# A change to a kernel

A Trainium2 kernel in raw Bass. Each change is traced through the code before it is run; then its result is given, and at the end why.

## The inputs

From the reference program:

~~~python
D_MODEL = 1024
BATCH = 1
SEQ = 256
DEPTH = 1
LRU_WIDTH = 512
LRU_BLOCKS = 8
LRU_BD = LRU_WIDTH // LRU_BLOCKS
LRU_C = 8.0
CONV_W = 4
DIFF_HEADS = 4
DIFF_HD = 64
DIFF_QBLK = 128
SWA_HEADS = 8
SWA_KV_HEADS = 2
SWA_GROUP = SWA_HEADS // SWA_KV_HEADS
SWA_HD = 64
WINDOW = 128
SWA_BLK = WINDOW
N_BRANCHES = 3
BRANCH_WIDTH = 512
REL_BUCKETS = 32
REL_MAX_DIST = 128
N_ATTN_HEADS = DIFF_HEADS + SWA_HEADS
N_EXPERTS = 32
TOP_K = 4
D_FF = 1024
SWIGLU_LIMIT = 7.0
SWIGLU_ALPHA = 1.702
MOE_BLK = 128
NORM_EPS = 1e-6
NEG_INF = -1e30
IN_SPLITS = (LRU_WIDTH, LRU_WIDTH,
             DIFF_HEADS * 2 * DIFF_HD, DIFF_HEADS * 2 * DIFF_HD, DIFF_HEADS * 2 * DIFF_HD,
             SWA_HEADS * SWA_HD, SWA_KV_HEADS * SWA_HD, SWA_KV_HEADS * SWA_HD,
             N_BRANCHES * D_MODEL)
IN_WIDTH = sum(IN_SPLITS)
MEM_LEN = 256
SSM_WIDTH = 512
SSM_GROUP = 16
SSM_GROUPS = SSM_WIDTH // SSM_GROUP
SSM_STATE = 64
DSA_HEADS = 8
DSA_HEAD_DIM = 64
IDX_HEADS = 4
IDX_DIM = 64
def setup_inputs(seed=0):
    out = dict(first_inputs(seed))
    for name, value in second_inputs(seed + 1).items():
        if name != "x":
            out[name + "_2"] = value
    return out
def setup_inputs(seed=0):
    import zlib
    import numpy as np
    out = dict(_drawn_inputs(seed))
    spreads = {}
    factors = {'norm_mix': 3.009,
     'lru_ba': 8.0,
     'lru_bx': 8.0,
     'diff_qnorm': 3.5,
     'diff_knorm': 8.0,
     'diff_subln': 3.221,
     'swa_qnorm': 6.079,
     'swa_knorm': 4.982,
     'swa_sinks': 5.72,
     'b1': 4.225,
     'b2': 5.015,
     'g_mem_2': 8.0,
     'lam_re_2': 200.0,
     'c_re_2': 175.616,
     'g_q_2': 30.292,
     'g_k_2': 28.281,
     'g_qm_2': 8.0,
     'g_km_2': 8.0,
     'b_expert_2': 34.092,
     'lam_im_2': 64.0,
     'log_dt_2': 64.0,
     'b_re_2': 64.0,
     'b_im_2': 64.0,
     'c_im_2': 64.0,
     'w_glu_2': 4.536,
     'g_ffn_2': 6.79,
     'b_group_2': 8.0}
    for name, (base, spread) in spreads.items():
        noise = np.random.default_rng([zlib.crc32(name.encode()), seed]).standard_normal(out[name].shape)
        drawn = base * np.exp(spread * noise) if base else spread * noise
        out[name] = jnp.asarray(drawn.astype(out[name].dtype))
    for name, factor in factors.items():
        out[name] = (out[name] * factor).astype(out[name].dtype)
    return out
~~~

## The kernel

This version passes the check below. Parts that the changes do not touch are left out, as marked.

~~~python
import math
from contextlib import ExitStack
import numpy as np
import concourse.bass as bass
from concourse import mybir
ALU = mybir.AluOpType
ACT = mybir.ActivationFunctionType
F32 = mybir.dt.float32
I32 = mybir.dt.int32
AX = mybir.AxisListType.X
NSLOT = 6
SLOT = 4096
NEG = -1.0e30
LOW = -3.0e38
NE = 32
D = 1024
class Line:
    def __init__(self, sem, chained):
        self.sem, self.chained, self.items, self.count, self.pending = sem, chained, [], 0, []
    def do(self, fn, *after, inc=True):
        waits = [w for w in list(after) + self.pending if w is not None]
        self.pending = []
        if self.chained and self.count:
            waits.append((self.sem, self.count))
        self.items.append((fn, waits, self.sem if inc else None, 1))
        if inc:
            self.count += 1
        return (self.sem, self.count)
    def dma(self, fn, sem_count, *after):
        waits = [w for w in list(after) + self.pending if w is not None]
        self.pending = []
# ... lines 32 to 51 stand in the diff
def bc(ap, axis, shape):
    return ap.unsqueeze(axis).to_broadcast(shape)
def two_blocks(nc, a, out):
    ctx = ExitStack()
    with ctx:
        sem = lambda name: ctx.enter_context(nc.semaphore(name))
        T = Line(sem("s_pe"), False)
        S = Line(sem("s_act"), True)
        V = Line(sem("s_dve"), True)
# ... lines 61 to 72 stand in the diff
            n = int(np.prod(shape))
            v = ar[:, off:off + n] if part is None else ar[part[0]:part[1], off:off + n]
            if len(shape) == 2:
                v = v.rearrange("p (a b) -> p a b", a=shape[0])
            elif len(shape) == 3:
                v = v.rearrange("p (a b c) -> p a b c", a=shape[0], b=shape[1])
            return v
        bank_at = [0]
        def bank():
            b = banks[bank_at[0] % 8]
            bank_at[0] += 1
            return b
        def group(b, outap, pairs, *after):
            for i, (l, r) in enumerate(pairs):
                w = (list(after) + b.free) if i == 0 else []
                tok = T.do(lambda e, o=outap, l=l, r=r, st=(i == 0), sp=(i == len(pairs) - 1):
                           e.matmul(o, l, r, start=st, stop=sp), *w, inc=(i == len(pairs) - 1))
            b.free = []
            return tok
        def turn(b, outap, inap, idt, *after):
            tok = T.do(lambda e: e.transpose(outap, inap, idt), *after, *b.free)
            b.free = []
            return tok
        def phase():
            marks = [l.now() for l in (T, S, V, G)]
            for l in (T, S, V, G):
                l.pending += [m for m in marks if m is not None]
        w_at = [0]
        def weights(src, *shape):
            i = w_at[0] % NSLOT
            w_at[0] += 1
            n = int(np.prod(shape))
            dst = ring[:, i * SLOT:i * SLOT + n]
            if len(shape) == 2:
                dst = dst.rearrange("p (a b) -> p a b", a=shape[0])
            elif len(shape) == 3:
                dst = dst.rearrange("p (a b c) -> p a b c", a=shape[0], b=shape[1])
            tok = Q.dma(lambda e: e.dma_start(dst, src), slots[i], slot_free[i])
            return dst, tok, i
        misc_at = [0]
        def load(dst, src, *after, line=None, group_=None):
            if group_ is None:
                group_ = misc[misc_at[0] % len(misc)]
                misc_at[0] += 1
            return (line or Q).dma(lambda e: e.dma_start(dst, src), group_, *after)
        def act(o, i, f, *after, bias=None, scale=None, acc=None):
            kw = {}
            if bias is not None:
                kw["bias"] = bias
            if scale is not None:
                kw["scale"] = scale
            if acc is not None:
                kw["accum_out"] = acc
            return S.do(lambda e: e.activation(o, i, f, **kw), *after)
        def ts(o, i, s1, s2, op0, op1, *after, line=V):
            return line.do(lambda e: e.tensor_scalar(o, i, s1, s2, op0, op1) if s2 is not None
                           else e.tensor_scalar(o, i, s1, None, op0), *after)
        def tt(o, x, y, op, *after, line=V):
            return line.do(lambda e: e.tensor_tensor(o, x, y, op), *after)
        def stt(o, x, s, y, op0, op1, *after):
            return V.do(lambda e: e.scalar_tensor_tensor(out=o, in0=x, scalar=s, in1=y, op0=op0, op1=op1), *after)
        def copy(o, i, *after):
            return V.do(lambda e: e.tensor_copy(o, i), *after)
        def red(o, i, op, *after):
            return V.do(lambda e: e.tensor_reduce(o, i, AX, op), *after)
        def recip(o, i, *after):
            return V.do(lambda e: e.reciprocal(o, i), *after)
        def fill(o, v, *after, line=V):
            return line.do(lambda e: e.memset(o, v), *after)
# ... lines 142 to 153 stand in the diff
        YV = V_(Y, 2, 1024)
        GM, GF = V_(GR, 1024), V_(GR + 1024, 1024)
        VC = V_(VCo, 128)
        col_at = [COL]
        def cols(*shape):
            n = int(np.prod(shape))
            o = col_at[0]
            col_at[0] += n
            assert col_at[0] <= COL + 736
            return V_(o, *shape)
        def rms_cols(src, junk, width, eps, *after):
            n = src.shape[1]
            ss, r = cols(n), cols(n)
            for i in range(n):
                t = act(junk[:, i, :], src[:, i, :], ACT.Square, *after, acc=ss[:, i:i + 1])
# ... lines 169 to 175 stand in the diff
        at = {}
        row = [0]
        def vec(name, src, n, width=128, dup=False):
            at[name] = row[0]
            for h in range(2 if dup else 1):
                t = load(V_(M0, 128, part=(row[0], row[0] + n))[:, h * width:(h + 1) * width], src, group_=vr_sem)
            row[0] += n
            return t
        z = fill(VR, 0.0)
        Q.pending.append(z)
# ... lines 186 to 203 left out
        for nm, k in (("dqn", "diff_qnorm"), ("dkn", "diff_knorm"), ("sqn", "swa_qnorm"), ("skn", "swa_knorm")):
            vr_tok = vec(nm, a[k][0:1, :], 1, 64, dup=True)
        assert row[0] <= 128
        bsem = [sem("s_b"), 0]
        b_router, lamv, sinks = cols(32), cols(4, 64), cols(8)
        load(b_router, a["b_router"][0:1, :].partition_broadcast(128), group_=bsem)
        load(lamv, a["diff_lambda"][0:1].partition_broadcast(128), group_=bsem)
        load(sinks, a["swa_sinks"][0:1, :].partition_broadcast(128), group_=bsem)
        rel = V_(M0 + 128, 12, part=(0, 32))
        load(rel, a["rel_bias"], group_=bsem)
        bg = V_(M0 + 256, 2, 1024, part=(0, 1))
        load(bg, a["b_ada"][0:1, :].rearrange("o (s d) -> o s d", s=6)[:, 2:6:3, :], group_=bsem)
        load(V_(B2o, 1024, part=(0, 32)), a["b2"][0], group_=bsem)
        b1r = V_(M0 + 2304, 2, 256)
        b_tok = load(b1r, a["b1"][0].rearrange("e (c q) -> (e c) q", q=256)
                     .rearrange("(t r) q -> r t q", t=2), group_=bsem)
        b = bank()
        t = turn(b, b.t[:, 0:128], VR, ident, vr_tok, c_tok)
# ... lines 222 to 234 stand in the diff
        cc_tok = tt(cc, vcol("c", 0, 8), sc_, ALU.mult, t)
        CB = V_(M0 + 3072, 8, 128)
        cb_tok = copy(CB, bc(cc, 2, [128, 8, 128]))
        mod = cols(2, 16)
        for part in range(6):
            for half in range(2):
                w, wt, wi = weights(a["w_ada"][0].rearrange("(k p) n -> p k n", p=128)
                                    [:, :, part * 1024 + half * 512:part * 1024 + half * 512 + 512], 8, 512)
                b = bank()
                if part in (2, 5):
                    g = GM if part == 2 else GF
                    pairs = [(CB[:, k, :], w[:, k, :]) for k in range(8)]
                    pairs.append((ones[0:1, :], bg[:, part // 3, half * 512:half * 512 + 512]))
                    t = group(b, b.t[:, :], pairs, wt, cb_tok, b_tok, c_tok)
                    b.free = [copy(g[:, half * 512:half * 512 + 512], b.t[:, :], t)]
                else:
# ... lines 251 to 254 left out
                    nm = "b_ada0" if part < 3 else "b_ada3"
# ... lines 256 to 258 left out
        for A, nm, p in ((A1, "norm_mix", 0), (A2, "norm_ffn", 1)):
# ... lines 260 to 264 left out
        b.free = [t]
        gsem = [sem("s_g"), 0]
        g_w = load(gd, gs, t, group_=gsem)
# ... lines 268 to 270 left out
        r_tok = load(R, bass.AP(gd.tensor, 0, [[1, 128], [384, 12], [1, 256]]), g_w, *[l.now() for l in (T, V, S)],
                     group_=gsem)
# ... lines 273 to 286 left out
        def proj_T(w_dram, c0, dst, hT, h_tok):
            w, wt, wi = weights(w_dram[:, :, c0:c0 + 512], 8, 512)
# ... lines 289 to 294 left out
        def proj_t(w_dram, c0, n, hT, h_tok, sink):
            w, wt, wi = weights(w_dram[:, :, c0:c0 + n], 8, n)
# ... lines 297 to 337 left out
        def soft_pair(scores, nk, scale, sink, mask, *after):
            u = unit[0] % 2
            unit[0] += 1
            P = pbuf[u]
            st = small[:, 64 + 16 * u:80 + 16 * u]
# ... lines 343 to 377 left out
        def heads(qT, kT, vtok, oT, nkeys, scale, sink_of, mask_of, bias_of, kv_of, k_at, *after):
            for tb in range(2):
                nk = nkeys(tb)
# ... lines 381 to 447 left out
        kpn = lambda w: w.rearrange("(k p) n -> p k n", p=128)
# ... lines 449 to 460 left out
        wsem = [sem("s_wa"), 0]
        for W, nm in ((WA, "lru_wa"), (WX, "lru_wx")):
            for hf in range(2):
                wa_tok = load(W[64 * hf:64 * hf + 64, :, 64 * hf:64 * hf + 64],
                              a[nm][0].rearrange("(c h) i j -> h i c j", h=2)[hf], z, group_=wsem)
# ... lines 466 to 476 left out
        sp = cols(4)
# ... lines 478 to 527 left out
        for tb in range(2):
            kc = 1 + tb
            nk = 128 * kc
            for h in range(4):
                sc = []
                for i in range(2):
                    lo = 64 * i
                    sc.append([(QT[lo:lo + 64, h, tb * 128:tb * 128 + 128], KT[lo:lo + 64, h, 0:nk]),
                               (j8, R[:, h, 256 - nk:256])])
                u, P, st = soft_pair(sc, nk, 0.125, None, None, qk, r_tok)
# ... lines 538 to 556 left out
        for tb in range(2):
# ... lines 558 to 570 left out
        x1 = merge(w_in, 3328, lambda n: wb[n].rearrange("(k p) n -> p k n", p=128), kpn(a["w_out"][0]),
                   [XRC, ODT, OST], HV, None, GM)
        phase()
        def router(wr_src, ncol, dst_bias, h_tok):
            W = V_(M0 + 13000, 8, ncol)
            rt = load(W, wr_src)
            L = V_(M0 + 12800, 2, ncol)
            b = bank()
            for tb in range(2):
                t = group(b, b.t[:, tb * 64:tb * 64 + ncol],
                          [(HV[:, k, tb * 128:tb * 128 + 128], W[:, k, :]) for k in range(8)], rt, h_tok)
            ps = b.t[:, 0:128].rearrange("p (b n) -> p b n", b=2)[:, :, 0:ncol]
            b.free = [tt(L, ps, bc(dst_bias, 1, [128, 2, ncol]), ALU.add, t)]
# ... lines 584 to 589 stand in the diff
        fill(E, LOW)
        copy(E[:, :, 0:32], L)
        for tb in range(2):
            top, nm4 = V_(M0 + 12200 + 16 * tb, 8), V_(M0 + 12240 + 2 * tb, 1)
            V.do(lambda e, tb=tb, top=top: e.max(top, E[:, tb, :]))
            ts(nm4, top[:, 0:1], -1.0, None, ALU.mult, None)
            t = act(CMB[:, tb, :], E[:, tb, 0:32], ACT.Exp, V.now(), bias=nm4)
            fill(top[:, 4:8], LOW)
            R2 = V_(M0 + 12300, 40)
            V.do(lambda e, tb=tb, top=top, R2=R2: e.match_replace(R2, top, E[:, tb, :], LOW))
            tt(R2, R2, E[:, tb, :], ALU.not_equal)
            tt(CMB[:, tb, :], CMB[:, tb, :], R2[:, 0:32], ALU.mult, t)
            sm = V_(M0 + 12250 + 2 * tb, 1)
            red(sm, CMB[:, tb, :], ALU.add)
            recip(sm, sm)
            cmb_tok = ts(CMB[:, tb, :], CMB[:, tb, :], sm, None, ALU.mult, None)
        CT = V_(M0 + 12400, 256, part=(0, 32))
        b = bank()
        for tb in range(2):
            t = turn(b, b.t[0:32, tb * 128:tb * 128 + 128], CMB[:, tb, :], ident, cmb_tok)
        ct_tok = copy(CT, b.t[0:32, 0:256], t)
        b.free = [ct_tok]
        for tb in range(2):
            for half in range(2):
                b = bank()
# ... lines 615 to 659 stand in the diff
        phase()
        col_at[0] = COL + 400
        h3 = normed(XV, XNV, HV, vcol("g_mix", 0, 8), None, V.now())
        phase()
        w_in2 = kpn(a["w_in_2"][0])
# ... lines 665 to 686 left out
        KMT, QMT = V_(S0 + 2048, 4, 256), V_(S0 + 3072, 4, 256)
# ... lines 688 to 692 left out
        for tb in range(2):
            for pr in range(2):
                sc = [[(QMT[:, 2 * pr + i, tb * 128:tb * 128 + 128], KMT[:, 2 * pr + i, :])] for i in range(2)]
                u, P, st = soft_pair(sc, 256, 128.0 ** -0.5, None, None, qk)
# ... lines 697 to 700 left out
                for i in range(2):
                    h = 2 * pr + i
                    p = group(b, b.t[:, i * 128:i * 128 + 128],
                              [(VM[:, c, h * 128:h * 128 + 128], ptbuf[u][:, 2 * i + c, :]) for c in range(2)], t)
                pt_free[u] = [p]
                b.free = [copy(OM[:, 2 * pr:2 * pr + 2, tb * 128:tb * 128 + 128],
                               b.t[:, 0:256].rearrange("p (i q) -> p i q", i=2), p)]
        phase()
        psem = [sem("s_pos"), 0]
        POS, PI_, INV = V_(GR, 2), V_(GR + 4, 2), V_(GR + 8, 32)
        PR, PRI = V_(GR + 64, 256), V_(GR + 320, 256)
        GQ, GK = V_(GR + 576, 64), V_(GR + 640, 64)
        free = [l.now() for l in (T, V, S, G)]
# ... lines 714 to 720 stand in the diff
        tt(own, pr2, bc(ident, 1, [128, 2, 128]), ALU.mult)
        red(POS, own, ALU.add)
        TWO_PI = 2.0 * math.pi
        C1 = 6.28125
        C2 = float(np.float32(TWO_PI - C1) // np.float32(2.0 ** -21) * np.float32(2.0 ** -21))
        C3 = TWO_PI - C1 - C2
        MAGIC = 12582912.0
        def sincos(ang, k, sn, cs):
            ts(k, ang, 1.0 / TWO_PI, None, ALU.mult, None)
            ts(k, k, MAGIC, None, ALU.add, None)
            ts(k, k, MAGIC, None, ALU.subtract, None)
# ... lines 732 to 739 left out
        for tb in range(2):
# ... lines 741 to 743 left out
        def rope(src, n):
            for tb in range(2):
                s4 = src[:, tb, :].rearrange("p (h w) -> p h w", w=64)
                lo, hi = s4[:, :, 0:32], s4[:, :, 32:64]
# ... lines 748 to 766 left out
        for src, dst in ((K2, KD), (KI, KID)):
# ... lines 768 to 776 left out
        MSK = V_(S0 + 2560, 2, 256)
        SCR, RL, VAL = V_(S0 + 3072, 256), V_(S0 + 3328, 2, 256), V_(S0 + 3840, 256)
        for tb in range(2):
            M = MSK[:, tb, :]
# ... lines 781 to 814 left out
        ssem = [sem("s_ssm"), 0]
        free = [l.now() for l in (T, V, S, G)]
        lr = V_(GR, 128, part=(0, 16))
        li = V_(GR + 128, 128, part=(0, 16))
        load(lr, a["lam_re_2"][0].rearrange("(j q) p -> j (q p)", q=2), *free, group_=ssem)
        load(li, a["lam_im_2"][0].rearrange("(j q) p -> j (q p)", q=2), group_=ssem)
        DT = V_(GR + 256, 16)
        DT2 = V_(XN, 16, 2)
        load(V_(XN, 32), a["log_dt_2"][0:1, :].partition_broadcast(128), group_=ssem)
        BR, BI = V_(S0, 16, 16), V_(S0 + 256, 16, 16)
        load(BR, a["b_re_2"][0].rearrange("(j q) p h -> (q p) j h", q=2), group_=ssem)
        load(BI, a["b_im_2"][0].rearrange("(j q) p h -> (q p) j h", q=2), group_=ssem)
        CR, CI = V_(S0 + 512, 4, 128), V_(S0 + 1024, 4, 128)
        z = fill(V_(S0 + 512, 1024), 0.0)
        for C, nm in ((CR, "c_re_2"), (CI, "c_im_2")):
            for aa in range(4):
                for hf in range(2):
                    p0 = 32 * aa + 16 * hf
                    src = a[nm][0].rearrange("(c g) h p -> g h c p", c=4)[2 * aa + hf]
                    s_tok = load(C[p0:p0 + 16, :, 64 * hf:64 * hf + 64], src, z, group_=ssem)
# ... lines 835 to 840 left out
        b.free = [copy(LI, b.t[:, 16:32])]
# ... lines 842 to 887 left out
        CT_, ST_ = V_(XN, 4, 256), V_(XN + 1024, 4, 256)
# ... lines 889 to 893 left out
        for c in range(4):
# ... lines 895 to 900 left out
            while n < 256:
                n2 = n + 1 if n == 1 else n
                if n > 1:
                    pc, ps_ = T1, T2
                    c0, s0 = CT_[:, :, n - 1:n], ST_[:, :, n - 1:n]
                    c1, s1 = CT_[:, :, 1:2], ST_[:, :, 1:2]
# ... lines 907 to 961 left out
        w, wt, wi = weights(a["w_glu_2"][0].rearrange("(k p) n -> p k n", p=128), 4, 512)
# ... lines 963 to 966 left out
        slot_free[wi] = t
# ... lines 968 to 976 left out
        h4 = normed(XV, XNV, HV, vcol("g_ffn", 0, 8), None, V.now())
        phase()
        esem = [sem("s_e"), 0]
        B36 = V_(GR, 36)
        load(B36[:, 0:4], a["b_group_2"][0:1, :].partition_broadcast(128), V.now(), group_=esem)
        be = load(B36[:, 4:36], a["b_expert_2"][0:1].rearrange("o g e -> o (g e)").partition_broadcast(128),
                  group_=esem)
        W36 = V_(M0 + 13000, 8, 36)
        rsem = [sem("s_r"), 0]
        load(W36[:, :, 0:4], kpn(a["w_group_2"][0]), V.now(), T.now(), group_=rsem)
        rt = load(W36[:, :, 4:36], kpn(a["w_expert_2"][0]), group_=rsem)
        L = V_(M0 + 12800, 2, 36)
        b = bank()
        for tb in range(2):
            t = group(b, b.t[:, tb * 64:tb * 64 + 36],
                      [(HV[:, k, tb * 128:tb * 128 + 128], W36[:, k, :]) for k in range(8)], rt, h4)
        ps = b.t[:, 0:128].rearrange("p (b n) -> p b n", b=2)[:, :, 0:36]
        b.free = [tt(L, ps, bc(B36, 1, [128, 2, 36]), ALU.add, t, be)]
        CMB = V_(GR + 64, 2, 32)
        for tb in range(2):
            c0 = M0 + 12000
            E16, R16, T8 = V_(c0, 16), V_(c0 + 16, 16), V_(c0 + 32, 8)
            nm, gs_, gg = V_(c0 + 40, 1), V_(c0 + 41, 1), V_(c0 + 42, 1)
# ... lines 1000 to 1012 left out
            g48 = bc(R16[:, 0:4], 2, [128, 4, 8])
            tt(e48, L[:, tb, 4:36].rearrange("p (g e) -> p g e", g=4), g48, ALU.mult)
            ts(R16[:, 0:4], R16[:, 0:4], -1.0, -NEG, ALU.add, ALU.mult)
            tt(e48, e48, g48, ALU.add)
            V.do(lambda e: e.max(T8, E40))
            ts(nm, T8[:, 0:1], -1.0, None, ALU.mult, None)
            t = act(EX, E40[:, 0:32], ACT.Exp, V.now(), bias=nm)
            fill(T8[:, 2:8], LOW)
            V.do(lambda e: e.match_replace(R40, T8, E40, LOW))
            tt(R40, R40, E40, ALU.not_equal)
            tt(EX, EX, R40[:, 0:32], ALU.mult, t)
            red(gs_, EX, ALU.add)
# ... lines 1025 to 1047 stand in the diff
        block = ctx.enter_context(nc.Block())
        @block.sync
        def _(e):
            Q.emit(e)
        @block.tensor
        def _(e):
            T.emit(e)
        @block.vector
        def _(e):
            V.emit(e)
        @block.scalar
        def _(e):
            S.emit(e)
        @block.gpsimd
# ... lines 1062 to 1068 stand in the diff
    d = 255 - np.arange(384)
    dd = np.maximum(d, 0)
    lr = np.log(np.maximum(dd, 1).astype(np.float32) / np.float32(16)) / np.float32(math.log(8.0))
    bucket = np.where(dd < 16, dd, np.minimum(16 + (lr * 16).astype(np.int32), 31))
    for i in range(384):
        if d[i] >= 0:
            c[bucket[i], 384 + i] = 1.0
# ... lines 1076 to 1082 stand in the diff
        "swa_sinks", "rel_bias", "w_branch", "w_out", "w_router", "b_router", "w1", "b1", "w2", "b2", "mem_2",
        "positions_2", "g_mix_2", "g_mem_2", "w_in_2", "lam_re_2", "lam_im_2", "log_dt_2", "b_re_2", "b_im_2",
        "c_re_2", "c_im_2", "d_skip_2", "w_glu_2", "g_q_2", "g_k_2", "g_qm_2", "g_km_2", "w_mem_kv_2", "w_up_ssm_2",
        "w_up_dsa_2", "w_up_mem_2", "w_out_2", "g_ffn_2", "w_group_2", "b_group_2", "w_expert_2", "b_expert_2",
        "w_gate_2", "w_up_2", "w_down_2"]
def kernel(**inputs):
# ... lines 1089 to 1092 left out
    inputs = dict(inputs)
    inputs["consts"] = constants()
# ... lines 1095 to 1102 left out
~~~

## The check

Each version is built for the chip and then run in the instruction-level simulator with its race detector on. The run must end, and the outputs must be finite and agree with the reference within bounds. A version can fail by a data race, a semaphore race, a deadlock, NaN or inf, wrong values, a read of memory that it has not written, or a refusal by the build. The simulator fills memory that was never written with NaN and refuses most reads of bytes that still belong to an earlier tile.

## Change 1, to the kernel above

~~~diff
--- before.py
+++ after.py
@@ -32,20 +32,52 @@
         sem_count[1] += 16
         self.items.append((fn, waits, sem_count[0], 16))
         return (sem_count[0], sem_count[1])
+    def wide(self, flag, *after):
+        self.items.append(("wide", list(after), flag, []))
+        self.outer, self.items = self.items, self.items[-1][3]
+    def narrow(self):
+        self.items = self.outer
     def now(self):
         return (self.sem, self.count) if self.count else None
-    def emit(self, eng):
-        seen = {}
-        for fn, waits, sem, n in self.items:
+    def emit(self, eng, seen=None, width=None):
+        seen = {} if seen is None else seen
+        for item in self.items if width is None else width[1]:
+            if item[0] == "wide":
+                _, waits, flag, body = item
+                for s, v in waits:
+                    if seen.get(id(s), 0) < v:
+                        eng.wait_ge(s, v)
+                        seen[id(s)] = v
+                val = eng.value_load(flag)
+                before = dict(seen)
+                with eng.If(val > 64):
+                    self.emit(eng, dict(before), (128, body))
+                with eng.Else():
+                    self.emit(eng, seen, (64, body))
+                continue
+            if item[0] == "region":
+                _, waits, flag, sub = item
+                for s, v in waits:
+                    if seen.get(id(s), 0) < v:
+                        eng.wait_ge(s, v)
+                        seen[id(s)] = v
+                val = eng.value_load(flag)
+                with eng.If(val > 0):
+                    sub.emit(eng, dict(seen))
+                continue
+            fn, waits, sem, n = item
             for s, v in waits:
                 if seen.get(id(s), 0) < v:
                     eng.wait_ge(s, v)
                     seen[id(s)] = v
             if fn is None:
                 continue
-            ins = fn(eng)
+            ins = fn(eng) if width is None or not isinstance(fn, Sized) else fn.at(eng, width[0])
             if sem is not None:
                 ins.then_inc(sem, n)
+class Sized:
+    def __init__(self, at):
+        self.at = at
 class Bank:
     def __init__(self, t):
         self.t, self.free = t, []
@@ -61,12 +93,12 @@
         G = Line(sem("s_pool"), True)
         Q = Line(None, False)
         ring = ctx.enter_context(nc.sbuf_tensor("ring", [128, NSLOT * SLOT], F32))
-        ar = ctx.enter_context(nc.sbuf_tensor("ar", [128, 28400], F32))
-        small = ctx.enter_context(nc.sbuf_tensor("small", [128, 160], F32))
+        ar = ctx.enter_context(nc.sbuf_tensor("ar", [128, 28480], F32))
+        small = ctx.enter_context(nc.sbuf_tensor("small", [128, 128], F32))
         banks = [Bank(ctx.enter_context(nc.psum_tensor(f"ps{i}", [128, 512], F32))) for i in range(8)]
         slots = [[sem(f"s_w{i}"), 0] for i in range(NSLOT)]
         slot_free = [None] * NSLOT
-        misc = [[sem(f"s_m{i}"), 0] for i in range(24)]
+        misc = [[sem(f"s_m{i}"), 0] for i in range(8)]
         s_out = [sem("s_out"), 0]
         gd = nc.dram_tensor("bias_rows", (12, 384), F32).ap()
         def V_(off, *shape, part=None):
@@ -142,12 +174,12 @@
         X, XN, HT, Y, GR = 0, 2048, 4096, 6144, 8192
         CST = 10240
         OHM = CST + 384
-        VCo = OHM + 768
+        VCo = OHM + 1024
         B1C = VCo + 128
         B2o = B1C + 512
         COL = B2o + 1024
         M0 = COL + 768
-        assert M0 + 14400 <= 28400, M0
+        assert M0 + 14400 <= 28480, M0
         ident, j8, ones = (V_(CST + 128 * i, 128) for i in range(3))
         XV, XNV = V_(X, 2, 1024), V_(XN, 2, 1024)
         HV = V_(HT, 8, 256)
@@ -169,7 +201,7 @@
             ts(ss, ss, 1.0 / width, eps, ALU.mult, ALU.add, t)
             t = act(ss, ss, ACT.Sqrt, V.now())
             return r, recip(r, ss, t)
-        c_tok = load(V_(CST, 1024 + 128), a["consts"][:, 0:1152])
+        c_tok = load(V_(CST, 1152 + 256), a["consts"][:, 0:1408])
         VR = V_(M0, 128)
         load_x = load(XV, a["x"][0].rearrange("(b p) d -> p b d", p=128))
         vr_sem = [sem("s_vr"), 0]
@@ -222,13 +254,15 @@
         vc_tok = copy(VC, b.t[:, 0:128], t)
         b.free = [vc_tok]
         vcol = lambda name, i=0, n=1: VC[:, at[name] + i:at[name] + i + n]
-        b1c = V_(B1C, 2, 256)
+        b1c = V_(B1C, 256, 2)
         b = bank()
         for par in range(2):
             for tb in range(2):
                 t = turn(b, b.t[:, par * 256 + tb * 128:par * 256 + tb * 128 + 128], b1r[:, tb, par:256:2], ident,
                          b_tok, c_tok)
-        b.free = [copy(V_(B1C, 512), b.t[:, :], t)]
+        for par in range(2):
+            b.free = [copy(b1c[:, :, par], b.t[:, par * 256:par * 256 + 256], t)]
+        iota, upper = V_(OHM + 768, 128), V_(OHM + 896, 128)
         sc_ = cols(8)
         cc = cols(8)
         t = act(sc_, vcol("c", 0, 8), ACT.Sigmoid, vc_tok)
@@ -584,6 +618,125 @@
             return L
         h2 = normed(XV, XNV, HV, A2, mod[:, 1, 0:8], V.now())
         phase()
+        RK, CO_, CNI = V_(M0 + 13312, 2, 32), V_(M0 + 13376, 2, 32), V_(M0 + 13440, 32)
+        FLG = V_(M0 + 13472, 2)
+        def ranks(cmb, cap, *after):
+            sel = V_(M0 + 13504, 2, 32)
+            ts(sel, cmb, 0.0, None, ALU.not_equal, None, *after)
+            t = V.now()
+            b = bank()
+            group(b, b.t[:, 0:32], [(upper, sel[:, 0, :])], t)
+            group(b, b.t[:, 32:64], [(upper, sel[:, 1, :]), (ones, sel[:, 0, :])])
+            p = group(b, b.t[:, 64:96], [(ones, sel[:, 0, :]), (ones, sel[:, 1, :])])
+            rk = b.t[:, 0:64].rearrange("p (b n) -> p b n", b=2)
+            ts(CO_, rk, float(cap), None, ALU.is_ge, None, p)
+            tt(CO_, CO_, cmb, ALU.mult)
+            stt(RK, rk, 1.0, sel, ALU.add, ALU.mult)
+            ts(RK, RK, -1.0, None, ALU.add, None)
+            copy(CNI.bitcast(I32), b.t[:, 64:96])
+            red(FLG[:, 0:1], b.t[:, 64:96], ALU.max)
+            b.free = [V.now()]
+            ts(FLG[:, 1:2], FLG[:, 0:1], float(cap), None, ALU.is_gt, None)
+            return copy(FLG[:, 0:1].bitcast(I32), FLG[:, 1:2])
+        def rows_again(dst, hT, t):
+            for k in range(0, 8, 2):
+                b = bank()
+                for i in range(2):
+                    for tb in range(2):
+                        p = turn(b, b.t[:, (2 * i + tb) * 128:(2 * i + tb) * 128 + 128],
+                                 hT[:, k + i, tb * 128:tb * 128 + 128], ident, t)
+                q = copy(dst[:, :, k * 128:k * 128 + 256].rearrange("p b (i d) -> p i b d", i=2),
+                         b.t[:, :].rearrange("p (i b d) -> p i b d", i=2, b=2), p)
+                b.free = [q]
+            return q
+        HGB = [V_(M0 + 1024 * i, 8, 128) for i in range(2)]
+        ATB = [V_(M0 + 2048 + 1024 * i, 8, 128) for i in range(2)]
+        YTB, YGB = V_(M0 + 4096, 8, 128), V_(M0 + 5120, 1024)
+        SB = [V_(M0 + 6144 + 256 * i, 2, 128) for i in range(2)]
+        SWB = V_(M0 + 6656, 2, 128)
+        SWT = [V_(M0 + 6912 + 256 * i, 256) for i in range(2)]
+        TM = [V_(M0 + 7424 + 768 * i, 768) for i in range(2)]
+        def gather(u, parts, state):
+            S_ = SB[u % 2]
+            for tb in range(2):
+                for e, c0, n in parts:
+                    ts(S_[:, tb, c0:c0 + n], iota[:, 0:n], RK[:, tb, e:e + 1], None, ALU.is_equal, None,
+                       state.get(("g", u - 2)))
+                    t = ts(SWB[:, tb, c0:c0 + n], iota[:, 0:n], RK[:, tb, e:e + 1], cmb_of[0][:, tb, e:e + 1],
+                           ALU.is_equal, ALU.mult, state.get(("w", u - 1)))
+            b = bank()
+            for tb in range(2):
+                p = turn(b, b.t[:, tb * 128:tb * 128 + 128], SWB[:, tb, :], ident, t)
+            state[("w", u)] = p
+            state[("swt", u)] = act(SWT[u % 2], b.t[:, 0:256], ACT.Copy, p, state.get(("sc", u - 2)))
+            b.free = [state[("swt", u)]]
+            for h in range(2):
+                b = bank()
+                for k in range(4):
+                    d0 = (4 * h + k) * 128
+                    p = group(b, b.t[:, k * 128:k * 128 + 128],
+                              [(XNV[:, tb, d0:d0 + 128], S_[:, tb, :]) for tb in range(2)], t, hm_tok[0])
+                q = act(HGB[u % 2][:, 4 * h:4 * h + 4, :], b.t[:, :].rearrange("p (k s) -> p k s", k=4), ACT.Copy, p,
+                        state.get(("l1", u - 2)))
+                b.free = [q]
+            state[("g", u)] = p
+            state[("hg", u)] = q
+        def turn_y(u, state):
+            for h in range(2):
+                b = bank()
+                for k in range(4):
+                    p = turn(b, b.t[:, k * 128:k * 128 + 128], YTB[:, 4 * h + k, :], ident, state[("yt", u)])
+                q = act(YGB[:, h * 512:h * 512 + 512], b.t[:, :], ACT.Copy, p, state.get(("sc", u - 1)))
+                b.free = [q]
+            state[("ty", u)] = p
+            state[("yg", u)] = q
+        def spread(u, state):
+            for tb in range(2):
+                for h in range(2):
+                    b = bank()
+                    p = group(b, b.t[:, :], [(SWT[u % 2][:, tb * 128:tb * 128 + 128], YGB[:, h * 512:h * 512 + 512])],
+                              state[("yg", u)], state[("swt", u)])
+                    o = YV[:, tb, h * 512:h * 512 + 512]
+                    b.free = [tt(o, b.t[:, :], o, ALU.add, p)]
+            state[("sc", u)] = p
+        hm_tok, cmb_of = [None], [None]
+        def sized_group(b, lo, pairs, *after):
+            for i, (l, r) in enumerate(pairs):
+                w = (list(after) + b.free) if i == 0 else []
+                tok = T.do(Sized(lambda e, n, o=b.t, l=l, r=r, st=(i == 0), sp=(i == len(pairs) - 1):
+                                 e.matmul(o[:, lo:lo + n], l, r[:, 0:n], start=st, stop=sp)), *w,
+                           inc=(i == len(pairs) - 1))
+            b.free = []
+            return tok
+        def regions(flag, flag_tok, body):
+            nonlocal T, S, V, G, Q, slots, slot_free, w_at
+            phase()
+            outer = (T, S, V, G, Q, slots, slot_free, w_at)
+            kept = [l.pending for l in (T, S, V, G)]
+            marks = [m for m in (l.now() for l in (T, S, V, G)) if m is not None]
+            inner = []
+            for l, nm in ((T, "t"), (S, "s"), (V, "v"), (G, "g"), (Q, "q")):
+                k = Line(None if nm == "q" else sem(f"r{nm}{len(made)}"), l.chained)
+                k.pending = list(marks)
+                l.items.append(("region", [flag_tok], flag, k))
+                inner.append(k)
+            made.append(1)
+            T, S, V, G, Q = inner
+            slots = [[sem(f"rw{i}_{len(made)}"), 0] for i in range(NSLOT)]
+            slot_free = [None] * NSLOT
+            w_at = [0]
+            for b in banks:
+                b.free = []
+            body()
+            last = [m for m in (l.now() for l in (T, S, V, G)) if m is not None]
+            for l in inner:
+                l.items.append((None, last, None, 0))
+            T, S, V, G, Q, slots, slot_free, w_at = outer
+            for l, k in zip((T, S, V, G), kept):
+                l.pending = k
+            for b in banks:
+                b.free = []
+        made = []
         L = router(kpn(a["w_router"][0]), 32, b_router, h2)
         E = V_(M0 + 12000, 2, 40)
         CMB = cols(2, 32)
@@ -615,45 +768,115 @@
                 t = group(b, b.t[:, :], [(CT[:, tb * 128:tb * 128 + 128],
                                           V_(B2o, 1024, part=(0, 32))[:, half * 512:half * 512 + 512])], ct_tok)
                 b.free = [copy(YV[:, tb, half * 512:half * 512 + 512], b.t[:, :], t)]
+        cmb_of[0] = CMB
+        flag_tok = ranks(CMB, 128, cmb_tok)
+        hm_tok[0] = rows_again(XNV, HV, h2)
+        for b in banks:
+            z = fill(b.t[:, :], 0.0, *b.free)
+            b.free = [z]
+        st1 = {}
+        l1 = [None] * 8
+        def units1():
+            for u in range(NE + 1):
+                if u < NE:
+                    gather(u, [(u, 0, 128)], st1)
+                    w1 = kpn(a["w1"][0, u])
+                    flag = CNI.bitcast(I32)[0:1, u:u + 1]
+                for half in range(2):
+                    if u < NE:
+                        T.wide(flag, flag_tok)
+                        for s in (2 * half, 2 * half + 1):
+                            w, wt, wi = weights(w1[:, :, s * 512:s * 512 + 512], 8, 512)
+                            b = bank()
+                            for f in range(2):
+                                for par in range(2):
+                                    t = sized_group(b, (2 * f + par) * 128,
+                                                    [(w[:, k, f * 256 + par:f * 256 + 256:2], HGB[u % 2][:, k, :])
+                                                     for k in range(8)], wt, st1[("hg", u)])
+                            l1[s] = (b, t)
+                            slot_free[wi] = t
+                        T.narrow()
+                        st1[("l1", u)] = t
+                        for s in (2 * half, 2 * half + 1):
+                            b, t = l1[s]
+                            M = TM[s % 2]
+                            x4 = M[:, 0:512].rearrange("p (f q n) -> p f q n", f=2, q=2)
+                            sg = M[:, 512:768].rearrange("p (f n) -> p f n", f=2)
+                            cb = u * 8 + 2 * s
+                            x3 = M[:, 0:512].rearrange("p (g n) -> p g n", g=4)
+                            b.free = [tt(x3, b.t[:, :].rearrange("p (g n) -> p g n", g=4),
+                                         bc(b1c[:, cb:cb + 2, :].rearrange("p c q -> p (c q)"), 2, [128, 4, 128]),
+                                         ALU.add, t)]
+                            q = ts(x3, x3, 7.0, None, ALU.min, None)
+                            s_ = act(sg, x4[:, :, 0, :], ACT.Sigmoid, q, scale=1.702)
+                            ts(x4[:, :, 1, :], x4[:, :, 1, :], -7.0, 1.0, ALU.max, ALU.add)
+                            tt(x4[:, :, 1, :], x4[:, :, 0, :], x4[:, :, 1, :], ALU.mult)
+                            q = tt(ATB[u % 2][:, 2 * s:2 * s + 2, :], x4[:, :, 1, :], sg, ALU.mult, s_,
+                                   st1.get(("l2", u - 2)))
+                        st1[("at", u)] = q
+                    if u > 0:
+                        (turn_y, spread)[half](u - 1, st1)
+                if u < NE:
+                    w2 = kpn(a["w2"][0, u])
+                    T.wide(flag, flag_tok)
+                    ys = []
+                    for h in range(2):
+                        w, wt, wi = weights(w2[:, :, h * 512:h * 512 + 512], 8, 512)
+                        b = bank()
+                        for f in range(4):
+                            t = sized_group(b, f * 128, [(w[:, k, f * 128:f * 128 + 128], ATB[u % 2][:, k, :])
+                                                         for k in range(8)], wt, st1[("at", u)])
+                        ys.append((b, t))
+                        slot_free[wi] = t
+                    T.narrow()
+                    st1[("l2", u)] = t
+                    for h, (b, t) in enumerate(ys):
+                        q = act(YTB[:, 4 * h:4 * h + 4, :], b.t[:, :].rearrange("p (k s) -> p k s", k=4), ACT.Copy, t,
+                                st1.get(("ty", u - 1)))
+                        b.free = [q]
+                    st1[("yt", u)] = q
+        units1()
         AT = [V_(M0 + 2048 * i, 8, 256) for i in range(2)]
-        at_free = [[], []]
         TMP = [[V_(M0 + 4096 + 768 * i + 256 * j, 256) for j in range(3)] for i in range(2)]
-        def down(e, w2, nk, AT_, a_tok, cmb):
-            ps = None
+        def down(e, w2, nk, A_, a_tok):
             for half in range(2):
                 w, wt, wi = weights(w2[:, :, half * 512:half * 512 + 512], nk, 512)
                 for tb in range(2):
                     b = bank()
-                    ps = group(b, b.t[:, :], [(AT_[:, k, tb * 128:tb * 128 + 128], w[:, k, :]) for k in range(nk)],
+                    ps = group(b, b.t[:, :], [(A_[:, k, tb * 128:tb * 128 + 128], w[:, k, :]) for k in range(nk)],
                                wt, a_tok)
                     o = YV[:, tb, half * 512:half * 512 + 512]
-                    b.free = [stt(o, b.t[:, :], cmb[:, tb, e:e + 1], o, ALU.mult, ALU.add, ps)]
+                    b.free = [stt(o, b.t[:, :], CO_[:, tb, e:e + 1], o, ALU.mult, ALU.add, ps)]
                 slot_free[wi] = ps
             return ps
-        n = 0
-        for e in range(NE):
-            A_ = AT[e % 2]
-            w1 = kpn(a["w1"][0, e])
-            for s in range(4):
-                w, wt, wi = weights(w1[:, :, s * 512:s * 512 + 512], 8, 512)
-                for f in range(2):
-                    fc = 2 * s + f
-                    b = bank()
-                    for par in range(2):
-                        t = group(b, b.t[:, par * 256:par * 256 + 256],
-                                  [(w[:, k, f * 256 + par:f * 256 + 256:2], HV[:, k, :]) for k in range(8)], wt, h2)
-                    glu, lin, sg = TMP[n % 2]
-                    n += 1
-                    cb = e * 8 + fc
-                    q = ts(glu, b.t[:, 0:256], b1c[:, 0, cb:cb + 1], 7.0, ALU.add, ALU.min, t)
-                    s_ = act(sg, glu, ACT.Sigmoid, q, scale=1.702)
-                    q = ts(lin, b.t[:, 256:512], b1c[:, 1, cb:cb + 1], 7.0, ALU.add, ALU.min)
-                    b.free = [q]
-                    ts(lin, lin, -7.0, 1.0, ALU.max, ALU.add)
-                    tt(lin, glu, lin, ALU.mult)
-                    q = tt(A_[:, fc, :], lin, sg, ALU.mult, s_, *at_free[e % 2])
-                slot_free[wi] = t
-            at_free[e % 2] = [down(e, kpn(a["w2"][0, e]), 8, A_, q, CMB)]
+        def past1():
+            n = 0
+            at_free = [[], []]
+            for e in range(NE):
+                A_ = AT[e % 2]
+                w1 = kpn(a["w1"][0, e])
+                for s in range(4):
+                    w, wt, wi = weights(w1[:, :, s * 512:s * 512 + 512], 8, 512)
+                    for f in range(2):
+                        fc = 2 * s + f
+                        b = bank()
+                        for par in range(2):
+                            t = group(b, b.t[:, par * 256:par * 256 + 256],
+                                      [(w[:, k, f * 256 + par:f * 256 + 256:2], HV[:, k, :]) for k in range(8)], wt)
+                        glu, lin, sg = TMP[n % 2]
+                        n += 1
+                        cb = e * 8 + fc
+                        q = ts(glu, b.t[:, 0:256], b1c[:, cb, 0:1], 7.0, ALU.add, ALU.min, t)
+                        s_ = act(sg, glu, ACT.Sigmoid, q, scale=1.702)
+                        q = ts(lin, b.t[:, 256:512], b1c[:, cb, 1:2], 7.0, ALU.add, ALU.min)
+                        b.free = [q]
+                        ts(lin, lin, -7.0, 1.0, ALU.max, ALU.add)
+                        tt(lin, glu, lin, ALU.mult)
+                        q = tt(A_[:, fc, :], lin, sg, ALU.mult, s_, *at_free[e % 2])
+                    slot_free[wi] = t
+                at_free[e % 2] = [down(e, kpn(a["w2"][0, e]), 8, A_, q)]
+        regions(FLG[0:1, 0:1].bitcast(I32), flag_tok, past1)
+        phase()
         for tb in range(2):
             tt(YV[:, tb, :], YV[:, tb, :], GF, ALU.mult)
         tt(XV, XV, YV, ALU.add)
@@ -714,7 +937,7 @@
         load(PRI.bitcast(I32), a["positions_2"][0:1, :].partition_broadcast(128), *free, group_=psem)
         load(GQ, a["g_q_2"][0:1, :].partition_broadcast(128), group_=psem)
         load(GK, a["g_k_2"][0:1, :].partition_broadcast(128), group_=psem)
-        pt = load(INV, a["consts"][:, 1152:1184], group_=psem)
+        pt = load(INV, a["consts"][:, 1408:1440], group_=psem)
         copy(PR, PRI.bitcast(I32), pt)
         pr2 = PR.rearrange("p (b q) -> p b q", b=2)
         own = V_(XN, 2, 128)
@@ -1025,23 +1248,78 @@
             recip(gs_, gs_)
             tt(gs_, gs_, gg, ALU.mult)
             ts(CMB[:, tb, :], EX, gs_, None, ALU.mult, None)
-        fill(YV, 0.0)
-        for e in range(NE):
-            A_ = AT[e % 2]
-            wg, gt_, gi = weights(kpn(a["w_gate_2"][0, e]), 8, 512)
-            wu, ut, ui = weights(kpn(a["w_up_2"][0, e]), 8, 512)
-            for f in range(4):
-                b = bank()
-                group(b, b.t[:, 0:256], [(wg[:, k, f * 128:f * 128 + 128], HV[:, k, :]) for k in range(8)], gt_, h4)
-                t = group(b, b.t[:, 256:512], [(wu[:, k, f * 128:f * 128 + 128], HV[:, k, :]) for k in range(8)], ut)
-                sg = TMP[n % 2][0]
-                n += 1
-                s_ = act(sg, b.t[:, 0:256], ACT.Sigmoid, t, V.now())
-                tt(sg, b.t[:, 0:256], sg, ALU.mult, s_)
-                q = tt(A_[:, f, :], b.t[:, 256:512], sg, ALU.mult, *at_free[e % 2])
-                b.free = [q]
-            slot_free[gi] = slot_free[ui] = t
-            at_free[e % 2] = [down(e, kpn(a["w_down_2"][0, e]), 4, A_, q, CMB)]
+        cmb_tok = fill(YV, 0.0)
+        cmb_of[0] = CMB
+        flag_tok = ranks(CMB, 64, cmb_tok)
+        hm_tok[0] = rows_again(XNV, HV, h4)
+        st2 = {}
+        def units2():
+            for u in range(NE // 2 + 1):
+                if u < NE // 2:
+                    gather(u, [(2 * u, 0, 64), (2 * u + 1, 64, 64)], st2)
+                for i in range(2):
+                    if u < NE // 2:
+                        e = 2 * u + i
+                        wg, gt_, gi = weights(kpn(a["w_gate_2"][0, e]), 8, 512)
+                        wu, ut, ui = weights(kpn(a["w_up_2"][0, e]), 8, 512)
+                        b = bank()
+                        for f in range(4):
+                            group(b, b.t[:, f * 64:f * 64 + 64],
+                                  [(wg[:, k, f * 128:f * 128 + 128], HGB[u % 2][:, k, 64 * i:64 * i + 64])
+                                   for k in range(8)], gt_, st2[("hg", u)])
+                        for f in range(4):
+                            t = group(b, b.t[:, 256 + f * 64:256 + f * 64 + 64],
+                                      [(wu[:, k, f * 128:f * 128 + 128], HGB[u % 2][:, k, 64 * i:64 * i + 64])
+                                       for k in range(8)], ut)
+                        slot_free[gi] = slot_free[ui] = t
+                        st2[("l1", u)] = t
+                        sg = TM[i][:, 0:256]
+                        s_ = act(sg, b.t[:, 0:256], ACT.Sigmoid, t, st2.get(("sg", i)))
+                        tt(sg, b.t[:, 0:256], sg, ALU.mult, s_)
+                        q = tt(ATB[u % 2][:, 0:4, 64 * i:64 * i + 64], b.t[:, 256:512].rearrange("p (f n) -> p f n", f=4),
+                               sg.rearrange("p (f n) -> p f n", f=4), ALU.mult, st2.get(("l2", u - 2)))
+                        st2[("sg", i)] = q
+                        b.free = [q]
+                        st2[("at", i)] = q
+                    if u > 0:
+                        (turn_y, spread)[i](u - 1, st2)
+                if u < NE // 2:
+                    for i in range(2):
+                        w, wt, wi = weights(kpn(a["w_down_2"][0, 2 * u + i]), 4, 1024)
+                        b = bank()
+                        for f in range(8):
+                            t = group(b, b.t[:, f * 64:f * 64 + 64],
+                                      [(w[:, k, f * 128:f * 128 + 128], ATB[u % 2][:, k, 64 * i:64 * i + 64])
+                                       for k in range(4)], wt, st2[("at", i)])
+                        slot_free[wi] = t
+                        q = act(YTB[:, :, 64 * i:64 * i + 64], b.t[:, :].rearrange("p (f n) -> p f n", f=8), ACT.Copy, t,
+                                st2.get(("ty", u - 1)))
+                        b.free = [q]
+                    st2[("l2", u)] = t
+                    st2[("yt", u)] = q
+        units2()
+        def past2():
+            n = 0
+            at_free = [[], []]
+            for e in range(NE):
+                A_ = AT[e % 2]
+                wg, gt_, gi = weights(kpn(a["w_gate_2"][0, e]), 8, 512)
+                wu, ut, ui = weights(kpn(a["w_up_2"][0, e]), 8, 512)
+                for f in range(4):
+                    b = bank()
+                    group(b, b.t[:, 0:256], [(wg[:, k, f * 128:f * 128 + 128], HV[:, k, :]) for k in range(8)], gt_)
+                    t = group(b, b.t[:, 256:512], [(wu[:, k, f * 128:f * 128 + 128], HV[:, k, :]) for k in range(8)],
+                              ut)
+                    sg = TMP[n % 2][0]
+                    n += 1
+                    s_ = act(sg, b.t[:, 0:256], ACT.Sigmoid, t, V.now())
+                    tt(sg, b.t[:, 0:256], sg, ALU.mult, s_)
+                    q = tt(A_[:, f, :], b.t[:, 256:512], sg, ALU.mult, *at_free[e % 2])
+                    b.free = [q]
+                slot_free[gi] = slot_free[ui] = t
+                at_free[e % 2] = [down(e, kpn(a["w_down_2"][0, e]), 4, A_, q)]
+        regions(FLG[0:1, 0:1].bitcast(I32), flag_tok, past2)
+        phase()
         t = tt(XV, XV, YV, ALU.add)
         done = Q.dma(lambda e: e.dma_start(out[0].rearrange("(b p) d -> p b d", p=128), XV), s_out, t)
         Q.items.append((None, [done], None, 0))
@@ -1062,7 +1340,7 @@
         def _(e):
             G.emit(e)
 def constants():
-    c = np.zeros((128, 1184), np.float32)
+    c = np.zeros((128, 1440), np.float32)
     c[:, 0:128] = np.eye(128)
     c[:, 128:256] = 8.0 * np.eye(128)[::-1]
     c[:, 256:384] = 1.0
@@ -1076,7 +1354,9 @@
     c[0:4, 768:1152] = np.where(d >= 0, 0.0, NEG)
     c[4:12, 768:1152] = np.where((d >= 0) & (d < 128), 0.0, NEG)
     inv = np.float32(1.0) / (np.float32(10000.0) ** (np.arange(0, 64, 2, dtype=np.float32) / np.float32(64)))
-    c[:, 1152:1184] = inv[None, :]
+    c[:, 1152:1280] = np.arange(128)[None, :]
+    c[:, 1280:1408] = np.triu(np.ones((128, 128)), 1)
+    c[:, 1408:1440] = inv[None, :]
     return c
 _INS = ["x", "c", "w_ada", "b_ada", "norm_mix", "norm_ffn", "w_in", "conv_w", "conv_b", "lru_wa", "lru_ba", "lru_wx",
         "lru_bx", "lru_lambda", "diff_qnorm", "diff_knorm", "diff_lambda", "diff_subln", "swa_qnorm", "swa_knorm",
~~~

### Trace

1. Hunks in order.
   - `Line`: adds `wide`/`narrow`, a recursive `emit`, "region" items and `Sized`.
   - Allocation: `ar` 28400→28480, `small` 160→128, `misc` 24→8 semaphores.
   - Layout: `VCo` moves by 256 columns, with a matching assert.
   - `c_tok` loads 1408 columns.
   - `b1c` becomes `(256, 2)`; `iota` and `upper` are named.
   - New helpers: `ranks`, `rows_again`, `gather`, `turn_y`, `spread`, `sized_group`, `regions`.
   - Block 1 experts: `units1`, then the conditional `past1` through `regions`.
   - `INV` reads consts 1408:1440.
   - Block 2 experts: `units2`, then the conditional `past2`.
   - `constants` widens to 1440.

2. Space. In bytes per partition, ring is 6·4096·4 = 98304, ar is 28480·4 = 113920 and small is 128·4 = 512. The sum is 212736. The Trainium skill's SBUF page gives about 208 KiB usable, which leaves only a small margin. The previous sum was 98304 + 113600 + 640 = 212544. M0 = 10240+384+1024+128+512+1024+768 = 14080, and M0+14400 = 28480, so the assert holds. The printed use of `small` is 64+16u to 80+16u, ending at 96 for u = 1. Any other uses would be in the lines left out.

3. Constants. OHM+768 = CST+1152 is `iota`, and OHM+896 = CST+1280 is `upper`. `constants` writes `np.arange` at 1152:1280, `np.triu(..., 1)` at 1280:1408 and `inv` at 1408:1440. The load ends at CST+1408 = VCo, so it does not run into `VC`. Closed.

4. `misc` with 8 semaphores. The printed users without `group_` are `c_tok`, `load_x` and the router's `rt`. Whether left-out loads wrap the list with two in flight cannot be counted from the printed lines.

5. `ranks`. `upper[k, m]` is 1 for m > k, so the matmul counts the earlier selected tokens. Block 1 adds `(ones, sel[:, 0, :])`. `RK` becomes rank, or -1 where unselected. `CO_` keeps the weights with rank ≥ cap. `sel` spans M0+13504 to 13568, inside the 14400, and the router's `W` ends at M0+13256, below `RK` at 13312. The last write of `FLG[:, 0:1].bitcast(I32)` is the returned token, and `CNI` is written earlier on the chained V line. Both flags are therefore ordered before `value_load`.

6. Could the 64-wide branch leave NaN in PSUM? `sized_group` writes `o[:, lo:lo + n]`, while the consumer reads all 128 columns per group. `z = fill(b.t[:, :], 0.0, *b.free)` fills every bank first, and later uses leave finite data. Stale slots meet zero rows of `SWT`, because their rank exceeds the count. The read is of written, finite bytes. Closed by the fill.

7. `units1` buffers, u = 0, 1, 2, ..., 31, 32.
   - `SB[u % 2]` waits on `("g", u - 2)`, and `SWB` on `("w", u - 1)`.
   - `HGB` waits on `("l1", u - 2)`, and `ATB` on `("l2", u - 2)`.
   - `YTB` at u waits on `("ty", u - 1)`, set by `turn_y(u - 1)` in the same trip. `YGB` waits on `("sc", u - 1)`, and `SWT` on `("sc", u - 2)`.
   - At u = 32 only `turn_y(31)` and `spread(31)` run.
   - Each bank pair in `l1` and `ys` gets its `b.free` before eight further `bank()` calls.
   Each reuse has a wait.

8. `wide`. `T.wide` redirects `items` to the body. Both branches emit the same waits and the same increments, with only `n` differing, so `T.count` holds on either path. `before = dict(seen)` keeps the If path separate. Closed.

9. `regions` at its first call. `made` is empty, so the inner lines have semaphores `rt0`, `rs0`, `rv0` and `rg0`. Each outer line gets `("region", [flag_tok], flag, k)`. Then `T, S, V, G, Q = inner` rebinds the enclosing names, `body()` runs and the names are restored. Which line does each helper append to during `body()`?
   - `group` uses `T.do`, `act` uses `S.do`, and `stt` and `copy` use `V.do`. These look the name up at call time and reach the inner lines.
   - `weights` uses `Q.dma`, which also reaches the inner line.
   - The unchanged helpers `def ts(o, i, s1, s2, op0, op1, *after, line=V)` and `def tt(o, x, y, op, *after, line=V)` take a default that Python evaluates when the `def` runs. That default is the outer V object, and rebinding V later does not alter it.

10. Following `past1` with e = 0, s = 0, f = 0. `t = group(...)` for par = 1 returns (rt0, 2), since each of the two groups increments once. `q = ts(glu, ..., ALU.min, t)` is called without `line`. It is appended to the outer V's `items`, after the region item, with a wait on (rt0, 2). It lies outside the `If`, so it is emitted unconditionally.

11. Flag 0, when no expert has more than 128 tokens. Every engine skips its sub-line. No instruction outside the region increments rt0, because those increments live only in inner T. The vector engine leaves the region and reaches `wait_ge(rt0, 2)` with rt0 at 0. The wait can never be met. The later `tt(YV[:, tb, :], YV[:, tb, :], GF, ALU.mult)` sits behind it, so the final store never runs.

12. Flag 1. Inner T runs its first groups. After four banks per half it comes round to a bank whose `b.free = [q]` is an outer V token. That instruction stands after the region in the vector stream. Inside the region, inner V holds the `stt` of `down`, which waits on `ps` from inner T. Inner T's `ps` waits on `a_tok`, again an outer V token from `tt(A_[:, fc, :], ...)`. The vector engine cannot leave the region until `stt` is satisfied, and `stt` needs work placed after the region. This is a cycle.

13. Is there a rescue in the restore step? `T, S, V, G, Q, slots, slot_free, w_at = outer` and the restored `pending` do not move items already appended. `l.items.append((None, last, None, 0))` adds waits only to the inner lines. Nothing removes the outer wait on rt0.

14. `past2` repeats the pattern: `tt(sg, b.t[:, 0:256], sg, ALU.mult, s_)` goes to the outer V with a wait on the inner S token. It is never reached. `units2` runs outside a region, where the default V and the current V are the same object, so it is not affected.

15. Ranking. The default-bound `line=V` stalls the vector engine on both flag values and every schedule, right after the first region if it is skipped or inside it if it is taken. The `misc` wrap and the small spare space are only unproved possibilities. The forecast is a hang in block 1, at the vector engine's wait on rt0 if the region is skipped, or inside the region if it is taken.

Verdict before the run: it deadlocks (chance of passing: 4 in 100).

### Result

The version deadlocked.

~~~text
DeadlockException: Deadlock detected!
simulate(): machine quiescent with 5 timeline(s) still parked — deadlock:
  The program has branches, so an instruction said to be still to come may never run.
  Core 0: DVE is stuck at I-33212 (EventSemaphore, just before kernel.py:160): rt0 (Sem123) is 0 and must be >= 2. PE I-16909 (Matmult, kernel.py:121) would have added 1, but PE has gone past it and it hasn't run.
  Core 0: SP is stuck at I-938 (EventSemaphore, just before kernel.py:149): s_pe (Sem100) is 1771 and must be >= 1797. PE I-22376 (Matmult, kernel.py:125) would add 1, but comes 1 instruction after I-22375, where PE is stuck; 1196 more instructions would add to it.
  Core 0: PL is stuck at I-43452 (TensorLoad, kernel.py:64): s_dve (Sem102) is 1258 and must be >= 3462. DVE I-33213 (TensorScalarPtr, kernel.py:160) would add 1, but comes 1 instruction after I-33212, where DVE is stuck; 2720 more instructions would add to it.
  Core 0: PE is stuck at I-22375 (EventSemaphore, just before kernel.py:125): s_dve (Sem102) is 1258 and must be >= 2545. DVE I-33213 (TensorScalarPtr, kernel.py:160) would add 1, but comes 1 instruction after I-33212, where DVE is stuck; 2720 more instructions would add to it.
  Core 0: ACT is stuck at I-42188 (EventSemaphore, just before kernel.py:158): s_dve (Sem102) is 1258 and must be >= 2541. DVE I-33213 (TensorScalarPtr, kernel.py:160) would add 1, but comes 1 instruction after I-33212, where DVE is stuck; 2720 more instructions would add to it.
~~~

## Trying a fix

Steps 9 to 11 found this fault: DVE I-33212 is the wait before the first `ts` of `past1`, placed on outer V by `line=V`; rt0 is 0, needs 2, and PE skipped its region. `tt` and `fill` share the slip. Pool's region load also lacks ordering against block 2's `FLG` write.

~~~diff
--- before.py
+++ after.py
@@ -157,9 +157,9 @@
                 kw["accum_out"] = acc
             return S.do(lambda e: e.activation(o, i, f, **kw), *after)
-        def ts(o, i, s1, s2, op0, op1, *after, line=V):
-            return line.do(lambda e: e.tensor_scalar(o, i, s1, s2, op0, op1) if s2 is not None
+        def ts(o, i, s1, s2, op0, op1, *after, line=None):
+            return (line or V).do(lambda e: e.tensor_scalar(o, i, s1, s2, op0, op1) if s2 is not None
                            else e.tensor_scalar(o, i, s1, None, op0), *after)
-        def tt(o, x, y, op, *after, line=V):
-            return line.do(lambda e: e.tensor_tensor(o, x, y, op), *after)
+        def tt(o, x, y, op, *after, line=None):
+            return (line or V).do(lambda e: e.tensor_tensor(o, x, y, op), *after)
         def stt(o, x, s, y, op0, op1, *after):
             return V.do(lambda e: e.scalar_tensor_tensor(out=o, in0=x, scalar=s, in1=y, op0=op0, op1=op1), *after)
@@ -170,6 +170,6 @@
         def recip(o, i, *after):
             return V.do(lambda e: e.reciprocal(o, i), *after)
-        def fill(o, v, *after, line=V):
-            return line.do(lambda e: e.memset(o, v), *after)
+        def fill(o, v, *after, line=None):
+            return (line or V).do(lambda e: e.memset(o, v), *after)
         X, XN, HT, Y, GR = 0, 2048, 4096, 6144, 8192
         CST = 10240
@@ -719,5 +719,6 @@
                 k = Line(None if nm == "q" else sem(f"r{nm}{len(made)}"), l.chained)
                 k.pending = list(marks)
-                l.items.append(("region", [flag_tok], flag, k))
+                if nm != "g":
+                    l.items.append(("region", [flag_tok], flag, k))
                 inner.append(k)
             made.append(1)
@@ -729,4 +730,5 @@
                 b.free = []
             body()
+            assert not G.items
             last = [m for m in (l.now() for l in (T, S, V, G)) if m is not None]
             for l in inner:
~~~

With V looked up at each call, every vector instruction of `past1` and `past2` joins the inner line, so skipped regions leave no wait on rt0. Pool has no work in either body; its bare load of `FLG`, with no later increment, could race with the second `ranks`, so it gets no region and an assert guards that. SBUF and semaphore totals stay the same. The remaining risk is block 2's code, which the hang kept from running, its values and buffer reuse included. Chance of passing: 77 in 100.

The patched version passed the check.

The run confirms the late lookup: both blocks end, and the values agree; the patched version was not run on a chip. The patch cures the fault and keeps both regions. The patch does not alter the flag of block 1, which the first run shows to be 0, so the passing run skipped the body of `past1`. Whether it entered `past2` is not shown. Dropping Pool's region was not tested alone, so the race on `FLG` that it removes is not proven. Its "no later increment" is borne out, up to the second region, by the first run's message. Pool waits there for `s_dve` to reach 3462, which is past the first region's flag token. A Pool instruction between the regions would have stopped earlier, at a wait set by the `phase()` after the first one. No printed `fill` stands in either region body.

## Why change 1 failed

Python evaluates a default argument once, when the `def` runs, and a wait placed outside a branch cannot rely on increments made only inside it. Both rules come from the language and the code. Before the change V was never rebound and the expert loops ran unconditionally.

A chip would hang too: the Trainium skill's hang page names unsatisfiable semaphore waits as a usual cause. With the flag set, the code shows a cycle instead (not run).

The trace in hindsight. The forecast was right. Step 9 decided it by noting that `line=V` is evaluated at the `def`, and steps 10 and 11 gave the exact wait. Step 12 is wrong in "After four banks per half": `past1` takes two banks per slice over four slices, eight in all, so the first bank reused is the first one of `down`. Its cycle still follows, but was not run. The first run settles that the flag of block 1 was 0 and that the build accepted the size, so the spare space was enough. The patched version keeps the eight `misc` semaphores and passes, so the wrap doubt of step 4 brought no fault.

To carry over. When a change redirects instruction emission by rebinding a name, check every helper that captured the old object as a default argument. Then check that no wait left outside a conditional region depends on an increment made only inside it.
